# A change to a kernel

A Trainium2 kernel in raw Bass. Each change is traced through the code before it is run; then its result is given, and at the end why.

## The inputs

From the reference program:

~~~python
D_MODEL = 1024
BATCH = 1
SEQ = 512
DEPTH = 2
GRID_W = 64
CTX_LEN = 256
HEAD_DIM = 64
ATTN_DIM = D_MODEL // 2
N_Q_HEADS = ATTN_DIM // HEAD_DIM
N_KV_HEADS = N_Q_HEADS // 4
Q_PER_KV = N_Q_HEADS // N_KV_HEADS
KV_DIM = N_KV_HEADS * HEAD_DIM
GMLP_DIM = D_MODEL - ATTN_DIM
GMLP_GROUP_DIM = 128
N_GMLP_GROUPS = GMLP_DIM // GMLP_GROUP_DIM
CHUNK = 128
MIX_DIM = ATTN_DIM + GMLP_DIM
IN_DIM = ATTN_DIM + 2 * KV_DIM + 2 * GMLP_DIM
FF_DIM = 4 * D_MODEL
Q_BLOCK = 128
ROPE_THETA = 10000.0
EPS = 1e-6
N_MOD = 6
D_MIX = 1024
MLA_HEADS = 6
MLA_Q_RANK = 256
MLA_KV_RANK = 128
MLA_NOPE = 64
MLA_ROPE = 32
MLA_V = 64
POOL_WINDOWS = (2, 4, 8, 16)
POOL_GROUP = 64
POOL_WIDTH = POOL_GROUP * len(POOL_WINDOWS)
FOX_HEADS = 6
FOX_HEAD_DIM = 64
FOX_GATE_BIAS_INIT = 2.0
BLOCK_Q = 128
D_FF = 2816
IN_Q_A = MLA_Q_RANK
IN_KV_A = MLA_KV_RANK
IN_K_ROPE = MLA_ROPE
IN_POOL = POOL_WIDTH
IN_FOX_QKV = 3 * FOX_HEADS * FOX_HEAD_DIM
IN_FOX_F = FOX_HEADS
_drawn_inputs = setup_inputs
def setup_inputs(seed=0):
    out = dict(first_inputs(seed))
    for name, value in second_inputs(seed + 1).items():
        if name != "x":
            out[name + "_2"] = value
    return out
def setup_inputs(seed=0):
    import zlib
    import numpy as np
    out = dict(_drawn_inputs(seed))
    spreads = {}
    factors = {'ctx': 3.222,
     'norm1_g': 4.04,
     'q_norm_g': 8.0,
     'k_norm_g': 8.0,
     'gmlp_norm_g': 6.942,
     'b_spatial': 7.113,
     'norm2_g': 2.79,
     'ffn1_norm_2': 8.0,
     'mix_norm_2': 7.382,
     'q_a_norm_2': 8.0,
     'kv_a_norm_2': 21.626,
     'pool_scale_2': 8.0,
     'ffn2_norm_2': 8.0,
     'final_norm_2': 7.877}
    for name, (base, spread) in spreads.items():
        noise = np.random.default_rng([zlib.crc32(name.encode()), seed]).standard_normal(out[name].shape)
        drawn = base * np.exp(spread * noise) if base else spread * noise
        out[name] = __import__('jax').numpy.asarray(drawn.astype(out[name].dtype))
    for name, factor in factors.items():
        out[name] = (out[name] * factor).astype(out[name].dtype)
    return out
~~~

## The kernel

This version passes the check below. Parts that the changes do not touch are left out, as marked.

~~~python
import math
import numpy as np
import concourse.bass as bass
from concourse import mybir
F32 = mybir.dt.float32
F32R = mybir.dt.float32r
ALU = mybir.AluOpType
ACT = mybir.ActivationFunctionType
AX = mybir.AxisListType
P = 128
D = 1024
KD = D // P
T = 512
C = 256
TT = T // P
CT = C // P
EPS = 1e-6
L = 2
# ... lines 19 to 71 left out
        for half in range(2):
# ... lines 73 to 79 left out
def build_program(nc, a, out):
    from contextlib import ExitStack
    ctx = ExitStack()
    with ctx:
        slab = ctx.enter_context(nc.sbuf_tensor("slab", [P, 53120], F32))
        at = [nc.sbuf_base - 53120 * 4]
        def place(name, shape, dt=F32, offset=None):
            size = 4 * int(np.prod(shape[1:]))
            where = at[0] if offset is None else offset
            t = nc.alloc_sbuf_tensor_at(name, shape, dt, offset=where)
            if offset is None:
                at[0] += -(-size // 32) * 32
                assert at[0] <= base0 + 53120 * 4, name
            return t
# ... lines 94 to 109 left out
        scr = place("scr", [P, 12288], F32, mid0)
# ... lines 111 to 130 left out
        mv = place("mv", [P, 12, 2])
# ... lines 132 to 137 stand in the diff
        ident_r = place("ident_r", [P, P], F32R)
# ... lines 139 to 146 left out
        ident = konst[:, K_IDENT:K_IDENT + P]
        def bank(b, n=BANK):
            return ps[:, b * BANK:b * BANK + n]
        def zt(i, s="lat"):
            if s == "lat":
                return z[:, i * T:(i + 1) * T]
            return z[:, 14 * T + i * C:14 * T + (i + 1) * C]
        X = {"lat": x_lat, "ctx": x_ctx}
        HH = {"lat": hh_lat, "ctx": hh_ctx}
        HL = {"lat": hl_lat, "ctx": hl_ctx}
# ... lines 157 to 163 stand in the diff
                 "fox_vt fox_vc fox_a fox_e fox_c c_hi c_lo c_rows sel_done o_zero r_const bd_zero pool_s pool_m pool_y pool_t pool_hi pool_lo "
# ... lines 165 to 169 left out
        S = {n: ctx.enter_context(nc.semaphore(n)) for n in names + dma_names}
# ... lines 171 to 189 left out
            def at(self, name, k):
                return self.base[name] + k
        def add_norm(sets, a_col, b_col, to_h=True, block2=False):
# ... lines 193 to 200 left out
        for l in range(L):
            both = ("lat", "ctx")
            more = both if l < L - 1 else ("lat",)
# ... lines 204 to 207 left out
            def gate(i, l=l):
# ... lines 209 to 215 stand in the diff
                nq = W[s] // P
                keys = C + T if s == "lat" else C
# ... lines 218 to 220 left out
                Stage("attention", dict(s_ready=U, s_max=U, p_exp=U, p_inv=U, p_norm=U, p_turned=groups, q_his=n_prep, q_los=n_prep,
                                        pt_act=groups // 2, pt_dve=groups // 2, pv_done=U, ao_copied=8,
                                        ao_hi=4, ao_lo=4, gm_hi=4 * len(more) * (s == "lat"), gm_lo=4 * len(more) * (s == "lat")),
                      first=True, s=s, l=l, nq=nq, heads=8, qk=heads_qk, last_keys=s == more[-1],
# ... lines 225 to 235 left out
        lat = ("lat",)
        for l in range(L):
            def half(s, m):
# ... lines 239 to 271 left out
        add_norm(lat, col(R_FIN), no_shift, to_h=False, block2=True)
# ... lines 273 to 288 left out
        def feed(st, blocks, per_chunk):
            first = len(feed_pieces)
            feed_ends[id(st)] = range(len(feed_blocks), len(feed_blocks) + len(blocks))
            for l, b in blocks:
                for k0 in range(0, KD, 2):
                    feed_pieces.append((len(feed_blocks), k0))
                feed_blocks.append((l, b))
            for c, n in enumerate(per_chunk):
                feed_of[id(st), c] = range(first, first + n)
                first += n
            assert first == len(feed_pieces)
# ... lines 300 to 306 stand in the diff
                feed(st, [(0, 10), (0, 11)], [1] * 8)
            elif st.kind in ("linear_sqrelu", "linear_r") and st.l == 0 and later and st.spec.get("src", "w_ff2") == "w_ff2":
                feed(st, [later.pop(0), later.pop(0)], [1] * 8)
        assert not later and len(feed_blocks) == 20
        def feeds(st):
            return id(st) in feed_ends
# ... lines 313 to 328 left out
        def mod_slot(n):
            at0 = scr[:, 2048 + n * 4096:6144 + n * 4096] if n < 2 else z[:, 6656:10752]
            return at0.rearrange("p (k m) -> p k m", k=KD)
# ... lines 332 to 338 stand in the diff
        k_rs = {"lat": scr[:, 5888:6400], "ctx": scr[:, 6400:6656]}
# ... lines 340 to 346 stand in the diff
        def g_bank(g, s):
# ... lines 348 to 363 stand in the diff
        wkv_b = scr[:, 11392:12160].rearrange("p (a h f) -> p a h f", a=2, h=MLA_H)
        mla_kt = [scr[:, 1920 + 512 * i:2432 + 512 * i] for i in range(6)]
# ... lines 366 to 375 left out
        def att_p(st, u, n):
            if st.first:
                return scr[:, (7424, 8192, 3584)[u % 3]:(7424, 8192, 3584)[u % 3] + n]
            return (scr[:, 8064:8576], scr[:, 8576:9088], zt(0), zt(1))[u % 4][:, 0:n]
# ... lines 380 to 385 stand in the diff
        norm_rs = {"lat": scr[:, 0:512], "ctx": scr[:, 512:768]}
        norm_tmp = [scr[:, 768 + 512 * i:1280 + 512 * i] for i in range(2)]
# ... lines 388 to 413 left out
            return sum(on_act(st, j) == act for j in range(i))
# ... lines 415 to 421 stand in the diff
        def prepares(st, u):
# ... lines 423 to 447 left out
        def k_part(s):
            return k_all[:, C:C + T] if s == "lat" else k_all[:, 0:C]
# ... lines 450 to 462 left out
        with nc.Block() as block:
# ... lines 464 to 620 left out
            def _(pe):
# ... lines 622 to 671 left out
                def column_sums(n, b):
                    pe.wait_ge(S["macc"], n + 1)
                    l, blk = feed_blocks[n]
                    for m in range(4):
                        for c in range(conds_of(l, blk)):
                            mm = nc.tensor.matmul(bank(b)[:, 2 * m + c:2 * m + c + 1], feed_acc(n, c)[:, m * P:(m + 1) * P],
                                                  one_col[:], start=True, stop=True)
                    mm.then_inc(S["msum"], 1)
# ... lines 680 to 689 left out
                for st in stages:
# ... lines 691 to 742 left out
                    elif st.kind == "linear_z":
                        def free(c, s):
                            pe.wait_ge(S["z_taken"], c + (st.at("z_taken", 0) + s - 1))
# ... lines 746 to 752 left out
                        def g_turn(j):
                            for i, s, t in g_tiles(j, st.more):
                                mm = nc.tensor.transpose(g_bank(i, s)[:, t * P:(t + 1) * P], zt(10 + i, s)[:, t * P:(t + 1) * P], ident)
                            mm.then_inc(S["g_turned"], 1)
                        def g_mix(j):
                            pe.wait_ge(S["g_hat"], st.at("g_hat", j + 1))
                            for i, s, t in g_tiles(j, st.more):
                                mm = nc.tensor.matmul(g_bank(i, s)[:, t * P:(t + 1) * P], zt(10 + i, s)[:, t * P:(t + 1) * P],
                                                      ws_t[:, i, :], start=True, stop=True)
                            mm.then_inc(S["g_mixed"], 1)
# ... lines 763 to 774 stand in the diff
                            if name == "lat":
# ... lines 776 to 781 left out
                            if c == 2:
                                pe.wait_ge(S["z_taken"], st.at("z_taken", 2))
                                for s, b in (("lat", 2), ("ctx", 3)):
# ... lines 785 to 838 stand in the diff
                            pe.wait_ge(S["h_lo"], st.at("h_lo", k + 1 - KD))
# ... lines 840 to 850 left out
                        def fox_values(j):
                            pe.wait_ge(S["z_taken"], st.at("z_taken", 7 + j))
# ... lines 853 to 920 left out
                    elif st.kind == "linear_glu":
# ... lines 922 to 924 left out
                        first = st.group == 0
                        run_linear(st, free, up_banks, {"lat": st.x}, inputs="h_lo" if first else None, sums=first)
                    elif st.kind == "linear_r":
                        if st.group is None:
                            pe.wait_ge(S["ao_lo"], st.at("ao_lo", 0))
                            if "w_out" == st.src:
                                pe.wait_ge(S["gm_lo"], st.at("gm_lo", 0))
# ... lines 932 to 938 left out
# ... lines 939 to 947 stand in the diff
# ... lines 948 to 957 left out
                        def scores(u):
                            hd, qt = unit(st, u)
                            n = n_keys(st, qt)
                            if u >= s_depth(st):
# ... lines 962 to 970 stand in the diff
                                    pe.wait_ge(S["k_los"], st.qk.at("k_los", 2 + 2 * (hd // 4)))
# ... lines 972 to 1007 left out
                        def values(v):
                            hd, qt = unit(st, v)
                            done = sum(w <= v for w, _ in groups)
                            for act in (True, False):
                                n = "pt_act" if act else "pt_dve"
                                if copies(st, done, act):
# ... lines 1014 to 1020 stand in the diff
# ... lines 1021 to 1050 left out
            def _(act):
                def split(g, slot, kt, width=None):
# ... lines 1053 to 1057 left out
                    turn = turns(g, slot)
                    act.wait_ge(w_loaded[slot], turn)
# ... lines 1060 to 1063 left out
                def root(dst, src):
                    return nc.scalar.activation(dst, src, ACT.Sqrt, bias=eps_col[:, 0:1])
                def deferred_root(st):
                    use_table(ACT.Sqrt)
                    act.wait_ge(S["sum_ready"], st.at("sum_ready", 1))
                    root(rstd2, bank(4)).then_inc(S["root_ready"], 1)
# ... lines 1070 to 1077 left out
                def prepare(qk, s, hd):
# ... lines 1079 to 1085 stand in the diff
                    for x, hi, lo in split2_of(hd):
                        hi_copy(hi, x).then_inc(S["q_his"], 1)
# ... lines 1088 to 1103 left out
                for st in stages:
                    if st.kind == "setup":
# ... lines 1106 to 1114 left out
                        for i in range(2 * (TT + CT)):
                            act.wait_ge(S["x_turned"], i + 1)
                            t, k0 = i // 2, 4 * (i % 2)
                            dst = x_lat[:, k0:k0 + 4, t * P:(t + 1) * P] if t < TT else \
# ... lines 1119 to 1135 left out
                    elif st.kind == "linear_z2":
                        deferred_root(st)
                        mx = st.mixer
                        for c in range(st.chunks):
# ... lines 1140 to 1175 left out
                            if c in (10, 11, 12):
                                j = c - 10
                                act.wait_ge(S["fox_vt"], mx.at("fox_vt", j + 1))
                                nc.scalar.activation(zt(11 + j), bank(4), ACT.Copy).then_inc(S["fox_vc"], 1)
# ... lines 1180 to 1185 left out
                    elif st.kind == "linear_z":
                        up_banks = {"lat": 0, "ctx": 4}
                        def hat(j):
                            act.wait_ge(S["g_rs"], st.at("g_rs", j + 1))
                            for n, (g, s, t) in enumerate(g_tiles(j, st.more)):
                                o = nc.scalar.activation(zt(10 + g, s)[:, t * P:(t + 1) * P], g_bank(g, s)[:, t * P:(t + 1) * P],
                                                         ACT.Identity, bias=gmu[:, n, :], scale=grs[:, n, :])
                            o.then_inc(S["g_hat"], 1)
                        def g_root(j):
                            n = len(g_tiles(j, st.more))
                            act.wait_ge(S["g_var"], st.at("g_var", j + 1))
                            nc.scalar.activation(grs[:, 0:n, :], grs[:, 0:n, :], ACT.Sqrt).then_inc(S["g_root"], 1)
# ... lines 1198 to 1212 stand in the diff
                            for name in sets:
                                b = bank(up_banks[name] + c % 2, W[name])
                                if t < 4:
                                    o = nc.scalar.activation(zt(t, name), b, ACT.Identity, scale=pc[:, R_QK + st.l:R_QK + st.l + 1])
# ... lines 1217 to 1248 stand in the diff
                                split(c + (st.chunk0 + 2 + s), s, nkt)
# ... lines 1250 to 1253 left out
                    elif st.kind == "linear_sqrelu":
                        def pair(c, nkt):
                            for s in range(2):
# ... lines 1257 to 1264 left out
                                for name in st.sets:
                                    dst = m1h_lat if name == "lat" else m1h_ctx
# ... lines 1267 to 1285 left out
                    elif st.kind == "attention":
# ... lines 1287 to 1289 left out
                        for u in range(U + lag(st) + 3):
# ... lines 1291 to 1297 left out
                            if u < U:
                                n = n_keys(st, unit(st, u)[1])
                                act.wait_ge(S["s_max"], st.at("s_max", u + 1))
                                if u > lag(st):
                                    done = sum(v < u - lag(st) for v, _ in groups)
# ... lines 1303 to 1315 stand in the diff
                                    act.wait_ge(S["pool_t"], st.mixer.at("pool_t", j + 1))
# ... lines 1317 to 1329 left out
            def _(dve):
                chain = [0]
                def link(ins):
                    chain[0] += 1
                    ins.then_inc(S["dve_chain"], 1)
                    dve.wait_ge(S["dve_chain"], chain[0])
# ... lines 1336 to 1390 left out
                def prepare(n, s, hd):
                    q, hi, lo = q_rows(s, hd)
                    dve.wait_ge(S["q_his"], n)
                    low(lo, q, hi).then_inc(S["q_los"], 1)
# ... lines 1395 to 1403 left out
                def lower_k(qk, kv):
                    own = slice(64 * kv, 64 * kv + 64)
                    dve.wait_ge(S["k_his"], qk.at("k_his", 2 * kv + 2))
                    for half in range(2):
                        low(k_lo[kv][64 * half:64 * half + 64, :], k_all[own, :], k_hi[own, kv, :]
                            ).then_inc(S["k_los"], 1)
                for st in stages:
# ... lines 1411 to 1433 left out
                                link(nc.vector.tensor_tensor(sq_tmp["ctx"], x_ctx[:, m, :], x_ctx[:, m, :], ALU.mult))
                                o = nc.vector.tensor_tensor(sq_sum["ctx"], sq_sum["ctx"], sq_tmp["ctx"], ALU.add)
                            else:
                                o = nc.vector.tensor_tensor(sq_sum["ctx"], x_ctx[:, 0, :], x_ctx[:, 0, :], ALU.mult)
# ... lines 1438 to 1444 left out
                    elif st.kind == "norm":
# ... lines 1446 to 1467 left out
                        for i, (m, s) in enumerate(items):
# ... lines 1469 to 1475 left out
                            else:
                                nc.vector.scalar_tensor_tensor(X[s][:, m, :], X[s][:, m, :], st.a_col(s, m),
                                                               rstd2, ALU.mult, ALU.mult).then_inc(S["y_ready"], 1)
                        if st.to_h:
                            lower(len(items) - 1)
                    elif st.kind == "linear_z":
                        add_biases()
                        def g_stats(j, first, last):
                            tiles = g_tiles(j, st.more)
                            for n in range(first, last):
                                g, s, t = tiles[n]
                                o = nc.vector.bn_stats(stats[:, n, :], g_bank(g, s)[:, t * P:(t + 1) * P])
                            link(o)
                            for n in range(first, last):
                                o = nc.vector.bn_aggr(mv[:, n, :], stats[:, n, :])
                            link(o)
                            if last == len(tiles):
                                nc.vector.tensor_scalar(grs[:, 0:last, :], mv[:, 0:last, 1:2], EPS, None, ALU.add
                                                        ).then_inc(S["g_var"], 1)
                        def g_rstd(j):
                            n = len(g_tiles(j, st.more))
                            dve.wait_ge(S["g_root"], st.at("g_root", j + 1))
# ... lines 1498 to 1506 stand in the diff
                                    o = nc.vector.scalar_tensor_tensor(
                                        zt(10 + g, s).rearrange("p (t c) -> p t c", t=nt),
# ... lines 1509 to 1519 stand in the diff
                            link(nc.vector.tensor_tensor(rope_tmp, bank(7), rope[:, 1, :], ALU.mult))
                            link(nc.vector.tensor_tensor(zt(i), zt(i), rope[:, 0, :], ALU.mult))
                            nc.vector.tensor_tensor(dst, zt(i), rope_tmp, ALU.add).then_inc(S["q_fin"], 1)
                        def modulation_done(n, b):
                            if feeds(st):
                                due.append((feed_ends[id(st)][n], b))
                                add_biases()
                        half = len(g_tiles(0, st.more)) // 2
# ... lines 1528 to 1580 stand in the diff
                        u2 = z[:, 3 * T:5 * T].rearrange("p (j t) -> p j t", j=2)
# ... lines 1582 to 1611 left out
                                    nc.vector.tensor_tensor(zt(t), bank(c % 2), rstd2, ALU.mult).then_inc(S["z_taken"], 1)
# ... lines 1613 to 1718 left out
                    elif st.kind == "linear_glu":
                        if st.group == 0:
                            deferred_rstd(st)
                        def pair(i, nkt):
# ... lines 1723 to 1733 left out
                            nc.vector.tensor_tensor(glu_t, glu_up, glu_silu, ALU.mult).then_inc(S["t_ready"], 1)
# ... lines 1735 to 1739 left out
                    elif st.kind == "attention":
# ... lines 1741 to 1748 left out
                        for u in range(U + lag(st) + 3):
                            if u < U:
# ... lines 1751 to 1763 stand in the diff
                                dve.wait_ge(S["p_exp"], st.at("p_exp", u))
                                nc.vector.reciprocal(rinv[:, i:i + 1], rsum[:, i:i + 1]).then_inc(S["p_inv"], 1)
# ... lines 1766 to 1771 left out
                            if st.first and u >= 4 and u % 2 == 0 and u // 2 - 1 <= len(st.gm):
                                s2, g = st.gm[u // 2 - 2]
                                dve.wait_ge(S["gm_hi"], st.at("gm_hi", u // 2 - 1))
                                low(HL[s2][:, 4 + g, :], zt(6 + g, s2), HH[s2][:, 4 + g, :]).then_inc(S["gm_lo"], 1)
# ... lines 1776 to 1793 left out
            def _(pool):
                chain = [0]
                def link(ins):
                    chain[0] += 1
                    ins.then_inc(S["pool_chain"], 1)
                    pool.wait_ge(S["pool_chain"], chain[0])
# ... lines 1800 to 1885 left out
~~~

## The check

Each version is built for the chip and then run in the instruction-level simulator with its race detector on. The run must end, and the outputs must be finite and agree with the reference within bounds. A version can fail by a data race, a semaphore race, a deadlock, NaN or inf, wrong values, a read of memory that it has not written, or a refusal by the build. The simulator fills memory that was never written with NaN and refuses most reads of bytes that still belong to an earlier tile. The race detector takes semaphore waits and drains, with what follows from them, as order. Queue order serves between TensorE's matmuls and transposes, except in the row-tile case below; on another engine it does not order a compute instruction's write after an earlier compute instruction's read, whatever the distance. It also counts as data races, when nothing orders them, two engines on one PSUM bank and 32-partition quadrant, reads included; two matmuls from different row tiles of one tiling mode into one bank and quadrant; and two Pool instructions in which different Q7 cores both read or both write the same 16 partitions, the cores being counted from each operand's start partition. A wait on an engine's compute instruction covers its earlier compute instructions. Most reads of SBUF or PSUM bytes last written under another tensor's name are refused, padding included.

## Change 1, to the kernel above

~~~diff
--- before.py
+++ after.py
@@ -132,6 +132,7 @@
         grs = place("grs", [P, 12, 1])
         gmu = place("gmu", [P, 12, 1])
         rq = place("rq", [P, 6, 8])
+        nrq = place("nrq", [P, 6, 8])
         nmax = place("nmax", [P, 4])
         rsum = place("rsum", [P, 4])
         rinv = place("rinv", [P, 4])
@@ -157,7 +158,7 @@
         W = {"lat": T, "ctx": C}
         names = ("w_hi w_lo chunk_done z_taken gate_taken up_taken silu_ready relu_ready t_ready mid_hi mid_lo r_taken "
                  "sq_done sumsq sum_ready root_ready rstd_ready norm_t h_hi h_lo "
-                 "warm_zero mod_used mod_taken mod_turned mod_added fd_free macc msum madd ws_turned ws_copied g_turned g_var g_root g_rs g_hat g_mixed gm_t gm_hi gm_lo "
+                 "warm_zero mod_used mod_taken mod_turned mod_added fd_free macc msum madd ws_turned ws_copied g_turned g_var g_root g_rs g_hat g_mixed g_out gm_t gm_hi gm_lo "
                  "k_ms k_root k_rs k_n q_ms q_root q_rs q_rot q_fin k_his k_los q_his q_los v_turned v_copied "
                  "s_ready s_max p_exp p_inv p_norm p_turned pt_act pt_dve pv_done ao_copied ao_hi ao_lo "
                  "mla_sq mla_ms mla_root mla_n mla_q mla_qc mla_kr mla_qf mla_k mla_kc mla_v mla_vc "
@@ -209,7 +210,7 @@
                 return lambda s, m: modv[:, l, bass.ds(24 * i + 16 + m, 1), 0 if s == "lat" else 1]
             add_norm(both, a_col(0), b_col(0))
             Stage("linear_z", dict(z_taken=14, ws_turned=1, ws_copied=1, g_turned=2, g_var=2, g_root=2, g_rs=2, g_hat=2, g_mixed=2,
-                                   gm_t=4, ws_loaded=80, k_ms=1, k_root=1, k_rs=1, k_n=2, q_ms=2, q_root=2, q_rs=2, q_rot=5, q_fin=5,
+                                   g_out=2, gm_t=4, ws_loaded=80, k_ms=1, k_root=1, k_rs=1, k_n=2, q_ms=1, q_root=1, q_rs=1, q_rot=5, q_fin=5,
                                    k_his=4, k_los=4, q_his=1, q_los=1, v_turned=1, v_copied=1), 14, w="w_in", l=l, sets=both, more=more)
             heads_qk = stages[-1]
             for s in more[::-1]:
@@ -300,7 +301,7 @@
         later = [(1, b) for b in range(12)]
         for st in stages:
             if st.kind == "linear_z" and st.l == 0:
-                feed(st, [(0, 4), (0, 5), (0, 6), (0, 7)], [2 if c in (3, 5, 7, 9) else 1 for c in range(12)])
+                feed(st, [(0, 4), (0, 5), (0, 6), (0, 7)], [2 if c in (1, 2, 3, 4) else 1 for c in range(12)])
             elif st.kind == "linear_r" and st.src == "w_out" and st.l == 0:
                 feed(st, [(0, 8), (0, 9)], [1] * 8)
             elif st.kind == "linear_sqrelu" and st.l == 0 and st.group == 0:
@@ -332,7 +333,7 @@
         mod_rows = scr[0:2, 10240:12288]
         def mod_cols(l, b):
             return modv[:, l, 4 * b:4 * b + 4, :]
-        Z1_TILES = (4, 5, 10, 11, 12, 13, 6, 7, 8, 9, 0, 1, 2, 3)
+        Z1_TILES = (4, 5, 10, 11, 12, 13, 0, 1, 2, 3, 6, 7, 8, 9)
         ws_raw = scr[:, 7424:7936].rearrange("p (g q) -> p g q", g=4)
         ws_t = scr[:, 7936:8448].rearrange("p (g q) -> p g q", g=4)
         ws_bias = scr[:, 8448:8960].rearrange("p (g q) -> p g q", g=4)
@@ -340,7 +341,7 @@
         rope_tmp = zt(5)
         def squares(t, s):
             if t in (2, 3):
-                return zt(8 + t, s)
+                return zt(6 + t, s)
             if s == "lat":
                 return scr[:, 9472:9984] if t == 1 else scr[:, 8960:9472]
             return scr[:, 256:512] if t == 1 else scr[:, 0:256]
@@ -348,16 +349,13 @@
             return bank((2, 6)[g % 2]) if s == "lat" else ps[:, 3 * BANK + C * (g % 2):3 * BANK + C * (g % 2) + C]
         def g_tiles(j, sets):
             return [(2 * j + i, s, t) for i in range(2) for s in sets for t in range(W[s] // P)]
-        def q_sums(b, sets, i0, i1):
+        def q_sums(sets):
             nt = TT + CT * ("ctx" in sets)
-            return bank(b)[:, 0:8 * nt].rearrange("p (t h) -> p t h", h=8)[:, :, 2 * i0:2 * i1]
-        def q_scales(sets, i0, i1):
-            nt = TT + CT * ("ctx" in sets)
-            return rq[:, 0:nt, 2 * i0:2 * i1]
+            return bank(2)[:, 0:8 * nt].rearrange("p (t h) -> p t h", h=8), rq[:, 0:nt, :], nrq[:, 0:nt, :]
         def q_scale(st, u):
             hd, qt = unit(st, u)
             t = qt + (TT if st.s == "ctx" else 0)
-            return rq[:, t, hd:hd + 1]
+            return rq[:, t, hd:hd + 1], nrq[:, t, hd:hd + 1]
         k_all = scr[:, 5120:5888]
         v_all = scr[:, 6656:7424].rearrange("p (t f) -> p t f", t=6)
         wq_b = scr[:, 0:1536].rearrange("p (k h m) -> p k h m", k=2, h=MLA_H)
@@ -380,6 +378,7 @@
         def att_pt(st, u, c0, c1):
             p0 = (8960 + 768 * (u % 3)) if st.first else 9088 + 512 * (u % 3)
             return scr[:, p0 + c0:p0 + c1]
+        att_junk = scr[:, 11264:12032]
         def att_out(st, n):
             p0 = 0 if st.first else 11136
             return scr[:, p0:p0 + n]
@@ -415,7 +414,7 @@
         def lag(st):
             return 2 if st.first else 3
         def s_slot(st, u, n):
-            b = 2 * (u % 2) if st.first else u % 4
+            b = 2 - 2 * (u % 2) if st.first else u % 4
             return ps[:, b * BANK:b * BANK + n]
         def s_depth(st):
             return 2 if st.first else 4
@@ -763,12 +762,12 @@
                         def rotate(i):
                             nc.tensor.matmul(bank(7), konst[:, K_ROT64:K_ROT64 + P], zt(i), start=True, stop=True
                                              ).then_inc(S["q_rot"], 1)
-                        def q_squares(b, i0, i1):
+                        def q_squares():
                             for s in st.more:
                                 for t in range(W[s] // P):
-                                    for i in range(i0, i1):
+                                    for i in range(4):
                                         c0 = 8 * (t + TT * (s == "ctx")) + 2 * i
-                                        mm = nc.tensor.matmul(bank(b)[:, c0:c0 + 2], squares(i, s)[:, t * P:(t + 1) * P],
+                                        mm = nc.tensor.matmul(bank(2)[:, c0:c0 + 2], squares(i, s)[:, t * P:(t + 1) * P],
                                                               konst[:, K_AVG64:K_AVG64 + P:HD], start=True, stop=True)
                             mm.then_inc(S["q_ms"], 1)
                         for c, name in [(0, "lat"), (1, "lat"), (0, "ctx"), (1, "ctx")] + [(c, s) for c in range(2, 14) for s in st.more]:
@@ -785,54 +784,53 @@
                                     mm = nc.tensor.matmul(bank(b, W[s]), konst[:, K_AVG64:K_AVG64 + P], squares(4, s),
                                                           start=True, stop=True)
                                 mm.then_inc(S["k_ms"], 1)
-                                for s, b in (("lat", 6), ("ctx", 7)):
+                                for s in ("lat", "ctx"):
                                     for t in range(W[s] // P):
-                                        mm = nc.tensor.transpose(bank(b)[:, t * P:(t + 1) * P], zt(5, s)[:, t * P:(t + 1) * P], ident)
+                                        dst = bank(6)[:, t * P:(t + 1) * P] if s == "lat" else bank(3)[:, C + t * P:C + (t + 1) * P]
+                                        mm = nc.tensor.transpose(dst, zt(5, s)[:, t * P:(t + 1) * P], ident)
                                 mm.then_inc(S["v_turned"], 1)
+                            if c == 3 and feeds(st):
+                                column_sums(0, 7)
                             if c == 4:
                                 pe.wait_ge(S["k_root"], st.at("k_root", 1))
                                 pe.wait_ge(S["v_copied"], st.at("v_copied", 1))
+                                pe.wait_ge(S["z_taken"], st.at("z_taken", 4))
+                                g_turn(0)
+                            if c == 5:
+                                if feeds(st):
+                                    pe.wait_ge(S["madd"], 2)
                                 pe.wait_ge(S["ws_loaded"], st.at("ws_loaded", 80))
                                 for g in range(4):
-                                    mm = nc.tensor.transpose(bank(2)[:, g * P:(g + 1) * P], ws_raw[:, g, :], ident)
+                                    mm = nc.tensor.transpose(bank(7)[:, g * P:(g + 1) * P], ws_raw[:, g, :], ident)
                                 mm.then_inc(S["ws_turned"], 1)
+                            if c == 6 and feeds(st):
+                                pe.wait_ge(S["ws_copied"], st.at("ws_copied", 1))
+                                column_sums(1, 7)
+                            if c == 7:
+                                pe.wait_ge(S["ws_copied"], st.at("ws_copied", 1))
+                                g_mix(0)
                                 if feeds(st):
-                                    column_sums(0, 7)
-                            if c == 5:
-                                pe.wait_ge(S["ws_copied"], st.at("ws_copied", 1))
-                                g_turn(0)
-                                if feeds(st):
-                                    pe.wait_ge(S["madd"], 2)
+                                    pe.wait_ge(S["madd"], 3)
                                 pe.wait_ge(S["k_n"], st.at("k_n", 2))
                                 rotate(4)
-                            if c == 6 and feeds(st):
-                                pe.wait_ge(S["q_fin"], st.at("q_fin", 1))
-                                column_sums(1, 7)
                             if c == 8:
-                                g_mix(0)
-                            if c == 9:
-                                pe.wait_ge(S["gm_t"], st.at("gm_t", 2))
+                                pe.wait_ge(S["g_out"], st.at("g_out", 1))
                                 g_turn(1)
+                            if c == 10:
+                                g_mix(1)
+                            if c in (8, 10, 11, 12):
+                                i = (8, 10, 11, 12).index(c)
+                                pe.wait_ge(S["z_taken"], st.at("z_taken", 7 + i))
+                                pe.wait_ge(S["q_fin"], st.at("q_fin", 1 + i))
+                                rotate(i)
+                            if c == 11:
+                                pe.wait_ge(S["g_out"], st.at("g_out", 2))
+                                pe.wait_ge(S["z_taken"], st.at("z_taken", 10))
+                                q_squares()
                                 if feeds(st):
-                                    pe.wait_ge(S["madd"], 3)
-                                    column_sums(2, 7)
-                            if c in (11, 12, 13):
-                                if c == 12:
-                                    g_mix(1)
-                                if c == 11 and feeds(st):
-                                    pe.wait_ge(S["madd"], 4)
-                                pe.wait_ge(S["z_taken"], st.at("z_taken", c))
-                                pe.wait_ge(S["q_fin"], st.at("q_fin", c - 10))
-                                rotate(c - 11)
-                            if c == 13:
-                                pe.wait_ge(S["gm_t"], st.at("gm_t", 4))
-                                q_squares(2, 0, 3)
-                        if feeds(st):
-                            column_sums(3, 3)
-                        pe.wait_ge(S["z_taken"], st.at("z_taken", 14))
-                        pe.wait_ge(S["q_fin"], st.at("q_fin", 4))
-                        rotate(3)
-                        q_squares(6, 3, 4)
+                                    column_sums(2, 6)
+                            if c == 12 and feeds(st):
+                                column_sums(3, 3)
                     elif st.kind == "linear_z2":
                         mx = st.mixer
                         def h_ready(k):
@@ -939,9 +937,10 @@
                         sums_of(st, (2, 6), "r_taken")
                     elif st.kind == "attention":
                         if st.first:
-                            pe.wait_ge(S["z_taken"], st.at("z_taken", 0))
-                            pe.wait_ge(S["gm_t"], st.at("gm_t", 0))
+                            pe.wait_ge(S["q_root"], st.at("q_root", 0))
                             pe.wait_ge(S["v_copied"], st.at("v_copied", 0))
+                            if st.l == 0:
+                                pe.wait_ge(S["madd"], 5)
                         else:
                             pe.wait_ge(S["r_const"], 4)
                             pe.wait_ge(S["z_taken"], st.at("z_taken", 0))
@@ -962,9 +961,7 @@
                                 pe.wait_ge(S["p_exp"], st.at("p_exp", u + 1 - s_depth(st)))
                             dst = s_slot(st, u, n)
                             if st.first and u == 1:
-                                pe.wait_ge(S["q_root"], st.at("q_root", -1))
-                                if st.l == 0:
-                                    pe.wait_ge(S["madd"], 5)
+                                pe.wait_ge(S["z_taken"], st.at("z_taken", 0))
                             if st.first:
                                 if qt == 0:
                                     pe.wait_ge(S["q_los"], st.at("q_los", hd))
@@ -1014,7 +1011,6 @@
                                     pe.wait_ge(S[n], st.at(n, copies(st, done, act)))
                             if st.first and v == 0:
                                 pe.wait_ge(S["q_fin"], st.at("q_fin", 0))
-                                pe.wait_ge(S["q_root"], st.at("q_root", 0))
                             if qt == 0 and hd >= 2:
                                 pe.wait_ge(S["ao_copied"], st.at("ao_copied", hd - 1))
                             nk = n_keys(st, qt) // P
@@ -1079,7 +1075,7 @@
                     if s == "lat":
                         act.wait_ge(S["q_fin"], qk.at("q_fin", 2 + hd // 2))
                     else:
-                        act.wait_ge(S["z_taken"], qk.at("z_taken", 11 + hd // 2))
+                        act.wait_ge(S["z_taken"], qk.at("z_taken", 7 + hd // 2))
                     q, hi, lo = q_rows(s, hd)
                     hi_copy(hi, q).then_inc(S["q_his"], 1)
                 def prepare2(st, hd):
@@ -1198,15 +1194,14 @@
                         for c in range(st.chunks):
                             split(st.chunk0 + c + 2, c % 2, KD if c < 12 else next_kt(st))
                             if c == 3:
-                                act.wait_ge(S["k_ms"], st.at("k_ms", 1))
+                                act.wait_ge(S["v_turned"], st.at("v_turned", 1))
                                 root(k_rs["lat"], bank(2))
                                 root(k_rs["ctx"], bank(3, C)).then_inc(S["k_root"], 1)
-                                act.wait_ge(S["v_turned"], st.at("v_turned", 1))
                                 nc.scalar.activation(v_all[:, 2:6, :].rearrange("p t f -> p (t f)"), bank(6), ACT.Copy)
-                                nc.scalar.activation(v_all[:, 0:2, :].rearrange("p t f -> p (t f)"), bank(7, C), ACT.Copy
+                                nc.scalar.activation(v_all[:, 0:2, :].rearrange("p t f -> p (t f)"), bank(3)[:, C:2 * C], ACT.Copy
                                                      ).then_inc(S["v_copied"], 1)
-                            if c in (7, 11):
-                                g_root((c - 7) // 4)
+                            if c in (6, 9):
+                                g_root((c - 6) // 3)
                             act.wait_ge(S["chunk_done"], st.chunk0 + c + 1)
                             t = Z1_TILES[c]
                             sets = st.sets if c < 2 else st.more
@@ -1217,32 +1212,29 @@
                                 else:
                                     o = nc.scalar.activation(zt(t, name), b, ACT.Gelu_apprx_tanh if t >= 6 else ACT.Copy)
                             if t <= 4:
-                                if t == 2:
-                                    act.wait_ge(S["gm_t"], st.at("gm_t", 1))
-                                if t == 3:
-                                    act.wait_ge(S["gm_t"], st.at("gm_t", 2))
                                 for name in sets:
                                     o = nc.scalar.activation(squares(t, name), bank(up_banks[name] + c % 2, W[name]), ACT.Square)
                             o.then_inc(S["z_taken"], 1)
-                            if c == 4:
+                            if c == 5:
                                 act.wait_ge(S["ws_turned"], st.at("ws_turned", 1))
-                                nc.scalar.activation(ws_t.rearrange("p g q -> p (g q)"), bank(2), ACT.Copy
+                                nc.scalar.activation(ws_t.rearrange("p g q -> p (g q)"), bank(7), ACT.Copy
                                                      ).then_inc(S["ws_copied"], 1)
-                            if c in (7, 11):
-                                hat((c - 7) // 4)
-                            if c in (8, 9):
-                                kv = c - 8
+                            if c in (6, 9):
+                                hat((c - 6) // 3)
+                            if c in (8, 10):
+                                kv = (c - 8) // 2
                                 act.wait_ge(S["q_fin"], st.at("q_fin", 1))
                                 for half in range(2):
                                     hi_copy(k_hi[64 * half:64 * half + 64, kv, :], k_all[64 * kv:64 * kv + 64, :]
                                             ).then_inc(S["k_his"], 1)
-                            if c == 13:
+                            if c == 11:
+                                act.wait_ge(S["q_ms"], st.at("q_ms", 1))
+                                sums, scales, _ = q_sums(st.more)
+                                root(scales, sums).then_inc(S["q_root"], 1)
+                            if c == 12:
                                 if feeds(st):
                                     act.wait_ge(S["fd_free"], 16)
                                 prepare(st, "ctx" if "ctx" in st.more else "lat", 0)
-                        for i0, i1, b in ((0, 3, 2), (3, 4, 6)):
-                            act.wait_ge(S["q_ms"], st.at("q_ms", 1 + i0 // 3))
-                            root(q_scales(st.more, i0, i1), q_sums(b, st.more, i0, i1)).then_inc(S["q_root"], 1)
                     elif st.kind == "linear_r":
                         def pair(c, nkt):
                             for s in range(2):
@@ -1303,13 +1295,14 @@
                                     act.wait_ge(S["p_turned"], st.at("p_turned", done))
                                 i = u % (lag(st) + 1)
                                 nc.scalar.activation(att_p(st, u, n), s_slot(st, u, n), ACT.Exp, bias=nmax[:, i:i + 1],
-                                                     scale=q_scale(st, u) if st.first else 1.0,
+                                                     scale=q_scale(st, u)[0] if st.first else 1.0,
                                                      accum_out=rsum[:, i:i + 1]).then_inc(S["p_exp"], 1)
                             v = u - lag(st) - 3
                             if 0 <= v < U - 1 and unit(st, v)[1] == st.nq - 1:
                                 take_out(st, unit(st, v)[0])
                             if st.first and u >= 3 and u % 2 and u // 2 <= len(st.gm):
                                 s2, g = st.gm[u // 2 - 1]
+                                act.wait_ge(S["gm_t"], st.qk.at("gm_t", g + 1))
                                 hi_copy(HH[s2][:, 4 + g, :], zt(6 + g, s2)).then_inc(S["gm_hi"], 1)
                             if not st.first and u == 6:
                                 for j in range(2):
@@ -1498,9 +1491,8 @@
                             link(nc.vector.reciprocal(grs[:, 0:n, :], grs[:, 0:n, :]))
                             nc.vector.scalar_tensor_tensor(gmu[:, 0:n, :], mv[:, 0:n, 0:1], -1.0, grs[:, 0:n, :], ALU.mult, ALU.mult
                                                            ).then_inc(S["g_rs"], 1)
-                        def gated(j):
+                        def mixed_out(j):
                             dve.wait_ge(S["g_mixed"], st.at("g_mixed", j + 1))
-                            dve.wait_ge(S["z_taken"], st.at("z_taken", 8 + 2 * j))
                             for g in (2 * j, 2 * j + 1):
                                 for s in st.more:
                                     nt = W[s] // P
@@ -1509,11 +1501,15 @@
                                         g_bank(g, s).rearrange("p (t c) -> p t c", t=nt),
                                         pc[:, R_GM + 4 * st.l + g:R_GM + 4 * st.l + g + 1],
                                         ws_bias[:, g:g + 1, :].to_broadcast([P, nt, P]), ALU.mult, ALU.add)
-                                link(o)
-                                for s in st.more:
-                                    o = nc.vector.tensor_tensor(zt(6 + g, s), zt(10 + g, s), zt(6 + g, s), ALU.mult)
-                                o.then_inc(S["gm_t"], 1)
-                        def turn(i, n, dst):
+                            o.then_inc(S["g_out"], 1)
+                        def gate_up(g, st=st):
+                            dve.wait_ge(S["g_out"], st.at("g_out", 1 + g // 2))
+                            dve.wait_ge(S["z_taken"], st.at("z_taken", 11 + g))
+                            for s in st.more:
+                                o = nc.vector.tensor_tensor(zt(6 + g, s), zt(10 + g, s), zt(6 + g, s), ALU.mult)
+                            o.then_inc(S["gm_t"], 1)
+                        st.spec["gate_up"] = gate_up
+                        def turn(i, n, dst, st=st):
                             dve.wait_ge(S["q_rot"], st.at("q_rot", n + 1))
                             if n:
                                 dve.wait_ge(S["q_fin"], st.at("q_fin", n))
@@ -1528,53 +1524,53 @@
                         for c in range(st.chunks):
                             add_pieces(st, c)
                             split(st.chunk0 + c + 2, c % 2, KD if c < 12 else next_kt(st))
+                            if c == 3:
+                                dve.wait_ge(S["k_root"], st.at("k_root", 1))
+                                nc.vector.reciprocal(k_rs["ctx"], k_rs["ctx"])
+                                modulation_done(0, 7)
                             if c == 4:
-                                dve.wait_ge(S["k_root"], st.at("k_root", 1))
-                                nc.vector.reciprocal(k_rs["lat"], k_rs["lat"])
-                                nc.vector.reciprocal(k_rs["ctx"], k_rs["ctx"]).then_inc(S["k_rs"], 1)
+                                nc.vector.reciprocal(k_rs["lat"], k_rs["lat"]).then_inc(S["k_rs"], 1)
+                            if c == 5:
+                                dve.wait_ge(S["g_turned"], st.at("g_turned", 1))
+                                g_stats(0, 0, 2 * half)
+                            if c == 6:
+                                g_rstd(0)
                                 dve.wait_ge(S["k_rs"], st.at("k_rs", 1))
                                 gk = pc[:, R_QK + 2 + st.l:R_QK + 3 + st.l]
                                 nc.vector.scalar_tensor_tensor(zt(4), zt(4), gk, k_rs["lat"], ALU.mult, ALU.mult
                                                                ).then_inc(S["k_n"], 1)
                                 nc.vector.scalar_tensor_tensor(k_part("ctx"), zt(4, "ctx"), gk, k_rs["ctx"], ALU.mult, ALU.mult
                                                                ).then_inc(S["k_n"], 1)
-                                modulation_done(0, 7)
-                            if c == 5:
-                                dve.wait_ge(S["rope_loaded"], 16)
-                                dve.wait_ge(S["g_turned"], st.at("g_turned", 1))
-                                g_stats(0, 0, half)
-                                turn(4, 0, k_part("lat"))
-                            if c == 6:
-                                g_stats(0, half, 2 * half)
                                 modulation_done(1, 7)
                             if c == 7:
-                                g_rstd(0)
+                                dve.wait_ge(S["ws_loaded"], st.at("ws_loaded", 80))
+                                mixed_out(0)
+                                dve.wait_ge(S["rope_loaded"], 16)
+                                turn(4, 0, k_part("lat"))
                             if c == 8:
-                                dve.wait_ge(S["ws_loaded"], st.at("ws_loaded", 80))
-                                gated(0)
+                                dve.wait_ge(S["g_turned"], st.at("g_turned", 2))
+                                g_stats(1, 0, 2 * half)
                             if c == 9:
-                                modulation_done(2, 7)
-                                dve.wait_ge(S["g_turned"], st.at("g_turned", 2))
-                                g_stats(1, 0, half)
-                                lower_k(st, 0)
-                            if c == 10:
-                                g_stats(1, half, 2 * half)
-                            if c == 11:
                                 g_rstd(1)
                                 turn(0, 1, zt(0))
+                            if c == 10:
+                                mixed_out(1)
+                                turn(1, 2, zt(1))
+                            if c == 11:
+                                turn(2, 3, zt(2))
+                                lower_k(st, 0)
                             if c == 12:
-                                gated(1)
-                                turn(1, 2, zt(1))
+                                turn(3, 4, zt(3))
+                                modulation_done(2, 6)
+                                dve.wait_ge(S["q_root"], st.at("q_root", 1))
+                                _, scales, negated = q_sums(st.more)
+                                link(nc.vector.reciprocal(scales, scales))
+                                nc.vector.tensor_scalar(negated, scales, -1.0, None, ALU.mult).then_inc(S["q_rs"], 1)
+                                prepare(st.at("q_his", 1), "ctx" if "ctx" in st.more else "lat", 0)
                             if c == 13:
-                                turn(2, 3, zt(2))
-                                prepare(st.at("q_his", 1), "ctx" if "ctx" in st.more else "lat", 0)
-                        for i0, i1 in ((0, 3), (3, 4)):
-                            dve.wait_ge(S["q_root"], st.at("q_root", 1 + i0 // 3))
-                            x = q_scales(st.more, i0, i1)
-                            nc.vector.reciprocal(x, x).then_inc(S["q_rs"], 1)
-                            if i0 == 0:
-                                turn(3, 4, zt(3))
-                        modulation_done(3, 3)
+                                modulation_done(3, 3)
+                                for g in range(3):
+                                    gate_up(g)
                     elif st.kind == "linear_z2":
                         deferred_rstd(st)
                         mx = st.mixer
@@ -1751,13 +1747,17 @@
                                 n = n_keys(st, unit(st, u)[1])
                                 i = u % (lag(st) + 1)
                                 dve.wait_ge(S["s_ready"], st.at("s_ready", u + 1))
-                                o = nc.vector.tensor_reduce(nmax[:, i:i + 1], s_slot(st, u, n), AX.X, ALU.max, negate=True)
                                 if st.first:
                                     if u == 0:
                                         dve.wait_ge(S["q_rs"], st.at("q_rs", 0))
-                                    link(o)
-                                    o = nc.vector.tensor_tensor(nmax[:, i:i + 1], nmax[:, i:i + 1], q_scale(st, u), ALU.mult)
-                                o.then_inc(S["s_max"], 1)
+                                    dve.wait_ge(S["s_max"], st.at("s_max", u))
+                                    nc.vector.tensor_scalar(att_junk[:, 0:n], s_slot(st, u, n), q_scale(st, u)[1], 3e38, ALU.mult,
+                                                            ALU.min, accum_out=nmax[:, i:i + 1]).then_inc(S["s_max"], 1)
+                                else:
+                                    nc.vector.tensor_reduce(nmax[:, i:i + 1], s_slot(st, u, n), AX.X, ALU.max, negate=True
+                                                            ).then_inc(S["s_max"], 1)
+                            if st.first and st.last_keys and u == 2:
+                                st.qk.gate_up(3)
                             if 1 <= u <= U:
                                 v = u - 1
                                 i = v % (lag(st) + 1)
~~~

### Trace

1. Hunks in order.
 - `nrq` placed, [P,6,8] fp32 (192 bytes); semaphore `g_out` added.
 - Stage counts: g_out=2, q_ms, q_root and q_rs now 1.
 - Feed doubles at c = 1..4.
 - `Z1_TILES`: q tiles 0..3 at indices 6..9, gate tiles 6..9 at 10..13.
 - `squares(2/3)` move to zt(8)/zt(9); all q sums go to bank 2.
 - `att_junk` = scr 11264:12032; first-attention slots start at bank 2.
 - PE linear_z is rescheduled; ctx V goes to bank 3's upper half, the ws transposes to bank 7, column sums to banks 7, 7, 6, 3.
 - Attention's PE start waits change; ACT's roots, hats and copies move.
 - DVE: `mixed_out` and `gate_up` replace `gated`; row maximum is a `tensor_scalar` with `accum_out`.

2. Feed pieces. Per chunk [1,2,2,2,2,1,1,1,1,1,1,1] sums to 16, the count `feed` asserts. Cumulative: 5 after c=2, 9 after c=4, 12 after c=7, 16 after c=11. Column sums sit at PE c = 3, 6, 11, 12, each after its block's fourth piece. `fd_free` 16 at ACT c=12 needs DVE work only up to c=11.

3. Early banks. At c=2 PE writes k sums into banks 2 and 3, then V into bank 6 and `bank(3)[:, C + t * P:...]`. Does ACT read bank 3 while PE still writes V there? ACT now waits `v_turned` before either root, and this covers the earlier k sums. The transpose may clear written bits, but the Trainium skill's PSUM page says `first_mm` clears bits and not data, so the k sums survive. At c=4 PE waits `k_root` and `v_copied` before `g_turn(0)` in 2, 6, 3: both readers are done.

4. Bank 7: sum 0 (c=3), read by DVE; PE c=5 waits `madd` 2 before the ws transposes; ACT copies them; PE c=6 waits `ws_copied` before sum 1; c=7 waits `madd` 3 before `rotate(4)`; each later rotate waits the previous `q_fin`, whose first link read bank 7. In layer 1 no sums are fed and `ws_copied` still guards the rotate. Every handover has a wait.

5. Deadlock, first trips. DVE c=3 waits `k_root` (ACT c=3, after PE c=2). Its `modulation_done(0,7)` needs PE c=3, whose weights were split at DVE c=1. DVE c=5 waits `g_turned` 1 from PE c=4, which needs z_taken 4, ACT c=3. ACT c=6 `g_root` needs `g_var` from DVE c=5; DVE c=6 answers with `g_rs`; ACT's hat gives PE c=7 its `g_hat`. No cycle.

6. Deadlock, middle and last. PE c=8: g_out 1 (DVE c=7), z_taken 7 (ACT c=6), q_fin 1 (DVE c=7). DVE c=8 gives the second g_var, ACT c=9 root and DVE c=9 rstd give hat 2, PE c=10 mixes, DVE c=10 gives g_out 2. PE c=10 rotate(1) needs q_fin 2, DVE c=9. PE c=11: z_taken 9, q_fin 3 (DVE c=10), g_out 2, z_taken 10. ACT c=11 then gets `q_ms`; DVE c=12 gets `q_root`. PE c=12 rotate(3) needs q_fin 4, DVE c=11. All point backward.

7. Squares. ACT writes zt(8), zt(9) as squares at indices 8 and 9 and overwrites them with gates at 12 and 13. Could PE still be reading? ACT c=11 waits `q_ms` before going on, so `q_squares` has finished. Tiles 0 and 1 reuse scr 8960 upward after `squares(4)`; `v_turned`, waited at ACT c=3, follows its reads.

8. grs, mv and stats. DVE c=8 rewrites them for j=1. ACT's hat(0) read `grs` and `gmu`; g_hat leads to g_mixed 1, which DVE waited at c=7. That same chain orders DVE's own earlier reads of `mv`, through `g_rs`.

9. Late banks. q sums fill columns 8t+2i, up to 48, in bank 2 after g_out 2, so `mixed_out(1)` has read banks 2, 6 and 3. Sum 2 in bank 6 and sum 3 in bank 3 come after the same wait. DVE takes them at c=12 and c=13.

10. Attention start. The first scores write banks 2 and 3: `q_root`, `v_copied` and `madd` 5 retire their readers in layer 0; in layer 1 g_out 2, already waited, retires the mixes. Does the removed z_taken wait expose banks 0, 1, 4 or 5? It stands before scores(1), which writes bank 0, and with lag 2 the first turning comes later on PE. Going from ctx attention to lat attention, p_norm of the last units must precede their transposes, so the old slots are read.

11. Gates. `gate_up(g)` waits z_taken 11+g, matching indices 10+g. Three run at c=13; the fourth runs at u==2 of the attention with `last_keys`, which is `more[-1]`: ctx in layer 0 (first, as `more[::-1]`), lat in layer 1. So it runs once per layer, giving gm_t = 4. ACT waits `gm_t` g+1 before `hi_copy`; the earliest use of g=3 is after u=2. DVE's `low` waits `gm_hi`, which follows. `st=st` binds the linear_z stage; the lookup `st.qk.gate_up` rests on left-out Stage code that serves other spec names.

12. Row maximum. Does `tensor_scalar(..., nrq, 3e38, mult, min, accum_out=nmax)` give the same bias? -rq·s is at most 3e38, and a min-reduction gives -max(rq·s) for positive rq. So 3e38 is harmless as a seed. One PSUM input, an fp32 [P,1] scalar and an SBUF output are legal on VectorE, and accumulator outputs exist for `tensor_scalar`. That the accumulator follows op1 is not stated by the Trainium skill.

13. Orders there. `att_junk` is rewritten each unit; `dve.wait_ge(S["s_max"], ...u)` orders it. nmax slot u%3 was read by exp u-3; scores(u) waited p_exp u-1, so `s_ready` covers it. `nrq` is written after a `link` and before `q_rs`, waited at u==0; ACT's `rq` read follows s_max.

14. Memory of `att_junk`. att_pt ends at 8960+768·3 = 11264, so they only touch. wkv_b at 11392 belongs to the later block, mod_rows to setup. The feed buffers' placement is left out and cannot be tested. `nrq` growth is small.

15. Forecast: no certain fault appears. The riskiest new access is the accumulating `tensor_scalar` into `nmax` and `att_junk`, ordered by the `s_max` wait; its residual risk is the reduction's meaning and the unseen buffers. A pass is expected.

Verdict before the run: it passes the check (chance of passing: 77 in 100).

### Result

The version passed the check. It also gave the right result on a Trainium2 chip.

## Why change 1 passed

A near version failed with a data race:

~~~text
RaceCondition: Single-core race (core 0)
READ(z_63) without proper synchronization with prior op WRITE(z_63) which is Activation instruction #55, but this READ is only synchronized with Activation instructions through #54.
Prior Instruction I-12013 : ACT Activation wait:S[chunk_done]>=4 out=[dt.float32@z_63_set+5632:[[10752, 128], [1, 512]]] in=[dt.float32@ps_set+512:[[4096, 128], [1, 512]], 0, 1, 0] func=ActivationFunctionType.Gelu_apprx_tanh 
[cut]
~~~

From that version to this one:

~~~diff
--- before.py
+++ after.py
@@ -795,4 +795,5 @@
                                 pe.wait_ge(S["k_root"], st.at("k_root", 1))
                                 pe.wait_ge(S["v_copied"], st.at("v_copied", 1))
+                                pe.wait_ge(S["z_taken"], st.at("z_taken", 4))
                                 g_turn(0)
                             if c == 5:
@@ -1750,4 +1751,5 @@
                                     if u == 0:
                                         dve.wait_ge(S["q_rs"], st.at("q_rs", 0))
+                                    dve.wait_ge(S["s_max"], st.at("s_max", u))
                                     nc.vector.tensor_scalar(att_junk[:, 0:n], s_slot(st, u, n), q_scale(st, u)[1], 3e38, ALU.mult,
                                                             ALU.min, accum_out=nmax[:, i:i + 1]).then_inc(S["s_max"], 1)
~~~

The easiest break is the moved `g_turn(0)`. It now runs at PE `c == 4` and transposes `zt(10)` and `zt(11)`, since `g_tiles(0, ...)` gives g = 0 and 1. `Z1_TILES[3]` is 11, so ACT writes `zt(11)` at c=3, from bank 0 + 3 % 2 = 1.

At c=3 ACT issues the `v_copied` copies before `act.wait_ge(S["chunk_done"], ...)` and the Gelu. A PE wait on `v_copied` therefore covers ACT only up to that copy. `pe.wait_ge(S["z_taken"], st.at("z_taken", 4))` covers the tile as well: four chunks, c=0 to 3.

The near version lacks that line. Its message names the unordered write: `chunk_done>=4`, offset 5632 = 11·512, input bank 1, Gelu. That is c=3, lat, tile 11. Sync "only through #54" fits the `v_copied` copy being #54. The reading instruction is cut, but of the two differing lines only the PE wait before `g_turn(0)` bears on a read of `zt(11)`; the other is a DVE wait in the attention. The reader is therefore the PE transpose in `g_turn(0)`.

The rule is the check's own: only semaphore waits and drains, with what follows from them, order two engines.

The other differing line, `dve.wait_ge(S["s_max"], ...)`, orders successive writes of `att_junk`; no run shown here lacks it alone.

The trace in hindsight. The forecast was right. No step tested the read of `zt(11)` as a data risk: step 5 mentions "which needs z_taken 4, ACT c=3" only to rule out a cycle, and step 3 closes `g_turn(0)` on the banks' readers alone. Step 13 did close the other line of the near diff.

Step 10, "The first scores write banks 2 and 3", is false for layer 0: the ctx stage runs first, with `keys = C`, 256 columns, so bank 2 only.

The pass, on the chip too, fits step 12's reading that the accumulator follows op1; it does not prove it, since the softmax cancels any bias that neither overflows nor underflows. It settles step 14's doubt about the placement of unseen buffers. Steps 2 (`fd_free`), 10 (turning banks), 11 (`st.qk.gate_up`) and 14 rested partly on left-out lines.

To carry over. When a PE read is moved earlier in a software-pipelined loop, check for each operand tile that a wait covers the instruction that writes it; a wait on an earlier instruction of the same engine, such as a copy issued before that write, does not.
